# Transformer block with attention, retention, gated merge and output projection

A Trainium2 kernel in raw Bass, and a series of changes to it. Each change is traced through the code, then its result is given.

The SyncE streams weight chunks through a ring of RING = 4 buffers; the ScalarE copies each to a float32r high part, the DVE subtracts to get the low part, and the PE forms three products per tile into acc banks chosen by block parity. Blocks of eight chunks run in phases: keys and values, queries, four mixed turns with attention, the attention branch, retention with its gates, the merge and the output projection. The mis banks hold transposes, scores and head outputs, which the ScalarE and DVE drain. Semaphores such as lo_ready, chunk_used, acc_free, gT_ready and y_scaled order the engines, and within the DVE the helper step waits on dve_step. In the passing kernel the DVE first raises acc_free, gT_ready and y_scaled by one, so their waits count one more than the events they name.

## The inputs

The reference program's inputs, by name, type and shape:

~~~text
x: float32 [1, 256, 2048]
norm_w: float32 [1, 2048]
w_in: float32 [1, 2048, 14848]
q_norm_w: float32 [1, 64]
k_norm_w: float32 [1, 64]
sinks: float32 [1, 32]
ret_gn_w: float32 [1, 2048]
w_br_attn: float32 [1, 2048, 2048]
w_br_ret: float32 [1, 2048, 2048]
w_out: float32 [1, 2048, 2048]
~~~

## The kernel

This version passes the check below. Parts that the changes do not touch are left out, as marked.

~~~python
from contextlib import ExitStack
import concourse.bass as bass
from concourse import mybir
P = 128
SEQ = 256
D = 2048
CHUNK = 64
HD = 64
HEADS = D // HD
KV_HEADS = 4
GROUP = HEADS // KV_HEADS
KVW = KV_HEADS * HD
RET_HEADS = 8
RET_QK = 128
RET_V = D // RET_HEADS
EPS = 1e-6
TOK = SEQ // P
KT = D // P
NB = 512
CPB = 8
KPC = KT // CPB
RING = 4
CT = NB // P
COL_AQ, COL_KV = 0, D
COL_AZ = COL_KV + 2 * KVW
COL_RQK = COL_AZ + D
COL_RV = COL_RQK + 2 * RET_HEADS * RET_QK
COL_RZ = COL_RV + D
COL_GA = COL_RZ + D
COL_GR = COL_GA + D
B_KV, B_Q, B_MIX, B_BRA, B_GA, B_GR0, B_MERGE, B_BR3, B_OUT, B_END = 0, 1, 5, 21, 25, 29, 30, 36, 37, 41
MIX_TURNS, MIX_BLOCKS = 4, 4
RET_TURNS, RET_PER = 2, 4
MERGE_TURNS = 3
FIRST_SPLITS = ((0,), (1, 2), (3,), ())
ALU = mybir.AluOpType
ACT = mybir.ActivationFunctionType
AX_X = mybir.AxisListType.X
F32 = mybir.dt.float32
F32R = mybir.dt.float32r
class Blk:
    def __init__(self, const, per_turn=0, turn=None):
        self.const, self.per_turn, self.turn = const, per_turn, turn
    def __add__(self, n):
        return Blk(self.const + n, self.per_turn, self.turn)
    def _value(self, factor, const):
        return const if self.turn is None else self.turn * (self.per_turn * factor) + const
    def chunks(self, c):
        return self._value(CPB, CPB * self.const + c)
    def loads(self, c):
        per_block = CPB // RING
        return self._value(16 * per_block, 16 * (per_block * self.const + c // RING + 1))
    def evacuated_before(self):
        assert self.per_turn % 2 == 0
        n = self.const // 2 + 1
        return n if self.turn is None else self.turn * (self.per_turn // 2) + n
    def evacuated(self):
        return self.evacuated_before() + 1
    @property
    def parity(self):
        return self.const % 2
    def reuses_slot(self, c):
        return self.turn is not None or CPB * self.const + c >= RING
class StepCount:
    def __init__(self, sem):
        self.sem, self.n, self.turn = sem, 0, None
    def enter(self, turn, per_turn):
        self.turn, self.per_turn, self.start = turn, per_turn, self.n
    def leave(self, turns):
        assert self.n - self.start == self.per_turn, (self.n - self.start, self.per_turn)
        self.n, self.turn = self.start + self.per_turn * turns, None
    def mark(self, instruction):
        instruction.then_inc(self.sem, 1)
        self.n += 1
    def value(self):
        return self.n if self.turn is None else self.turn * self.per_turn + self.n
def hybrid_block_kernel(nc, x, norm_w, w_in, q_norm_w, k_norm_w, sinks, ret_gn_w,
                        w_br_attn, w_br_ret, w_out, identity, distance, neg_slopes, decay, out):
    x_v = x.rearrange("b (t p) d -> p (b t) d", p=P)
    out_v = out.rearrange("b (t p) d -> p (b t) d", p=P)
    def weight_view(w):
        return w.rearrange("l (k p) n -> p (l k) n", p=P)
    w_in_v, w_bra_v, w_brr_v, w_out_v = (weight_view(w) for w in (w_in, w_br_attn, w_br_ret, w_out))
    with ExitStack() as ctx:
        at = [(nc.sbuf_base + 31) // 32 * 32]
        def region(size):
            start = at[0]
            at[0] += size
            return start
        def sb(name, shape, offset, dt=F32):
            size = 4
            for n in shape[1:]:
                size *= n
            end = (offset + size + 31) // 32 * 32
            return nc.alloc_sbuf_tensor_at(name, shape, dt, offset=offset), end
        KB = 1024
# ... lines 97 to 101 left out
        r_rv = region(16 * KB)
        r_rz = region(16 * KB)
        r_ya = region(16 * KB)
        r_stage = region(12 * KB)
# ... lines 106 to 114 left out
        decay_s, o = sb("decay_s", [P, RET_HEADS, SEQ], r_q)
        kstage, o = sb("kstage", [P, RET_PER, SEQ], o)
        ret_w, _ = sb("ret_w", [P, 2, 384], o)
        rqkT, _ = sb("rqkT", [P, 2 * RET_HEADS, SEQ], r_qk)
        rv, _ = sb("rv", [P, TOK, D], r_rv)
        x_s, _ = sb("x_s", [P, TOK, D], r_rv)
        mT_hi, _ = sb("mT_hi", [P, KT, SEQ], r_qk, F32R)
        mT_lo, _ = sb("mT_lo", [P, KT, SEQ], r_rv, F32R)
        rz, _ = sb("rz", [P, TOK, D], r_rz)
        squares, _ = sb("squares", [P, TOK, D], r_rz)
        res, _ = sb("res", [P, TOK, D], r_rz)
        y, _ = sb("y", [P, TOK, D], r_ya)
        kv, o = sb("kv", [P, TOK, NB], r_ya)
        v_low, o = sb("v_low", [HD, KVW], o)
        kdup, o = sb("kdup", [P, TOK, 2, HD], o)
        kT, o = sb("kT", [P, SEQ], o)
        scores, o = sb("scores", [P, 2, 320], o)
        probs, o = sb("probs", [P, 2, 320], o)
        pT, o = sb("pT", [P, 2, 384], o)
# ... lines 134 to 152 left out
        newton, o = sb("newton", [P, 72], o)
        neg_max, o = sb("neg_max", [P, GROUP, 2], o)
        row_max, o = sb("row_max", [P, 2, 2], o)
        denom, o = sb("denom", [P, 2, GROUP], o)
        sink_p, o = sb("sink_p", [P, 2, GROUP], o)
        bn, o = sb("bn", [P, 2, 2, 6], o)
        moments, o = sb("moments", [P, RET_PER, 2, 2], o)
        var_ret, o = sb("var_ret", [P, RET_PER * 2], o)
        rstd_ret, o = sb("rstd_ret", [P, RET_PER * 2], o)
        filler, o = sb("filler", [P, 1], o)
        assert o <= nc.sbuf_usable_end, (o, nc.sbuf_usable_end)
        acc = [[ctx.enter_context(nc.psum_tensor(f"acc{p}{t}", [P, NB], F32)) for t in range(TOK)]
               for p in range(2)]
        mis = [ctx.enter_context(nc.psum_tensor(f"mis{m}", [P, NB], F32)) for m in range(4)]
        def sem(name):
            return ctx.enter_context(nc.semaphore(name))
        raw_loaded = [sem(f"raw_loaded{s}") for s in range(RING)]
        hi_ready, lo_ready, chunk_used = sem("hi_ready"), sem("lo_ready"), sem("chunk_used")
        acc_free = [sem("acc_free0"), sem("acc_free1")]
        gate_ready = sem("gate_ready")
        x_loaded = [sem(f"x_loaded{g}") for g in range(4)]
# ... lines 174 to 182 left out
        sink_sum_ready, sink_exp_ready = sem("sink_sum_ready"), sem("sink_exp_ready")
        gated_ready, gT_done, gT_hi_ready, gT_ready = sem("gated_ready"), sem("gT_done"), sem("gT_hi_ready"), sem("gT_ready")
        rqkT_done, rqkT_ready = sem("rqkT_done"), sem("rqkT_ready")
        decay_loaded, keys_copied = sem("decay_loaded"), sem("keys_copied")
# ... lines 187 to 192 left out
        N_CONSTS = 9
        block = ctx.enter_context(nc.Block())
        @block.sync
        def _(sp):
            def load_chunk(b, c, view, col):
                if b.reuses_slot(c):
                    sp.wait_ge(lo_ready, b.chunks(c) - RING + 1)
                sp.dma_start(w_raw[:, c % RING], view[:, KPC * c:KPC * (c + 1), bass.ds(col, NB)]
                             ).then_inc(raw_loaded[c % RING], 16)
            def load_block(b, view, col):
                for c in range(CPB):
                    load_chunk(b, c, view, col)
            for c in range(CPB):
                if c < 4:
                    sp.dma_start(x_s[:, :, c * NB:(c + 1) * NB], x_v[:, :, c * NB:(c + 1) * NB]
                                 ).then_inc(x_loaded[c], 16)
                load_chunk(Blk(B_KV), c, w_in_v, COL_KV)
            with sp.Fori(0, 4) as i:
                load_block(Blk(B_Q, 1, i), w_in_v, COL_AQ + NB * i)
            with sp.Fori(0, MIX_TURNS) as i:
                for k, col in enumerate((COL_RQK, COL_AZ, COL_RV, COL_RZ)):
                    load_block(Blk(B_MIX + k, MIX_BLOCKS, i), w_in_v, col + NB * i)
            with sp.Fori(0, 4) as i:
                load_block(Blk(B_BRA, 1, i), w_bra_v, NB * i)
            with sp.Fori(0, 4) as i:
                load_block(Blk(B_GA, 1, i), w_in_v, COL_GA + NB * i)
            load_block(Blk(B_GR0), w_in_v, COL_GR)
            with sp.Fori(0, MERGE_TURNS) as i:
                load_block(Blk(B_MERGE, 2, i), w_brr_v, NB * i)
                load_block(Blk(B_MERGE + 1, 2, i), w_in_v, COL_GR + NB + NB * i)
            load_block(Blk(B_BR3), w_brr_v, 3 * NB)
            with sp.Fori(0, 4) as i:
                load_block(Blk(B_OUT, 1, i), w_out_v, NB * i)
            for f in range(4):
                for t in range(TOK):
                    sp.wait_ge(out_ready, TOK * f + t + 1)
                    sp.dma_start(out_v[:, t, f * NB:(f + 1) * NB], res[:, t, f * NB:(f + 1) * NB]
                                 ).then_inc(out_stored, 16)
            sp.wait_ge(out_stored, 16 * 4 * TOK)
        @block.gpsimd
        def _(pool):
            pool.wait_ge(acc_free[0], Blk(B_KV).evacuated())
            pool.dma_start(v_low[:, :], kv[HD:P, 0, KVW:2 * KVW]).then_inc(v_low_loaded, 16)
            pool.wait_ge(qk_staged, MIX_TURNS)
            pool.dma_start(decay_s[:, :, :], decay).then_inc(decay_loaded, 16)
            pool.wait_ge(ret_staged, RET_TURNS)
            pool.dma_start(res[:, :, :], x_v).then_inc(res_loaded, 16)
        @block.scalar
        def _(act):
            def split_at(first, place):
                b, c = first + place // CPB, place % CPB
                act.wait_ge(raw_loaded[c % RING], b.loads(c))
                if b.reuses_slot(c):
                    act.wait_ge(chunk_used, b.chunks(c) - RING + 1)
                nc.scalar.activation(w_hi[:, c % RING], w_raw[:, c % RING], ACT.Copy).then_inc(hi_ready, 1)
            def sigmoid_of(b, dst, merge_gate):
                act.wait_ge(chunk_used, b.chunks(CPB))
                for t in range(TOK):
                    ins = nc.scalar.activation(dst(t), acc[b.parity][t][:, :], ACT.Sigmoid,
                                               scale=rstd_x[:, t:t + 1])
                    if not merge_gate:
                        ins.then_inc(gate_ready, 1)
                if merge_gate:
                    ins.then_inc(acc_free[b.parity], 1)
            def root_of(n, v):
                act.wait_ge(var_ready, n)
                nc.scalar.activation(root[:, 0:v.shape[-1]], v, ACT.Sqrt).then_inc(root_ready, 1)
            act.dma_start(ident[:, :], identity).then_inc(ident_loaded, 16)
            act.dma_start(vec_rows[0:16, :], norm_w.rearrange("l (k p) -> (l k) p", p=P)).then_inc(consts_loaded, 16)
            act.dma_start(vec_rows[16:32, :], ret_gn_w.rearrange("l (k p) -> (l k) p", p=P)).then_inc(consts_loaded, 16)
            for k in range(2):
                act.dma_start(vec_rows[32:33, k * HD:(k + 1) * HD], q_norm_w).then_inc(consts_loaded, 16)
                act.dma_start(vec_rows[33:34, k * HD:(k + 1) * HD], k_norm_w).then_inc(consts_loaded, 16)
            act.dma_start(dist_s[:, :], distance).then_inc(consts_loaded, 16)
            act.dma_start(slopes_s[:, :], neg_slopes.broadcast_to([P, HEADS])).then_inc(consts_loaded, 16)
            act.dma_start(sinks_s[:, :], sinks.broadcast_to([P, HEADS])).then_inc(consts_loaded, 16)
            act.wait_ge(cols_ready, 1)
            for g in range(4):
                for m in (2 * g, 2 * g + 1):
                    act.wait_ge(xT_done, m + 1)
                    for e in range(2):
                        ins = nc.scalar.activation(hT_hi[:, 2 * m + e, :], mis[m % 4][:, e * SEQ:(e + 1) * SEQ],
                                                   ACT.Copy, scale=cols[:, 2 * m + e:2 * m + e + 1])
                    ins.then_inc(hT_hi_ready, 1)
                for c in FIRST_SPLITS[g]:
                    split_at(Blk(B_KV), c)
            for t in range(TOK):
                nc.scalar.activation(squares[:, t, :], x_s[:, t, :], ACT.Square,
                                     accum_out=ssq[:, t:t + 1]).then_inc(ssq_ready, 1)
            root_of(1, ssq[:, :])
            for place in range(4, 12):
                split_at(Blk(B_KV), place)
            with act.Fori(0, 2) as i:
                for place in range(4, 20):
                    split_at(Blk(B_Q, 2, i), place)
            root_of(2, qk_ss.rearrange("p t h -> p (t h)"))
            with act.Fori(0, MIX_TURNS) as i:
                b = Blk(B_MIX, MIX_BLOCKS, i)
                for place in range(4, 36):
                    split_at(b, place)
                    if place % 2 == 0 and 0 <= (place - 8) // 2 < GROUP:
                        h = (place - 8) // 2
                        act.wait_ge(neg_max_ready, GROUP * i + h + 1)
                        nc.scalar.activation(probs[:, h % 2, 0:128], scores[:, h % 2, 0:128], ACT.Exp,
                                             bias=neg_max[:, h, 0:1], accum_out=denom[:, 0, h:h + 1])
# ... lines 298 to 302 left out
                    if place == 24:
                        act.wait_ge(sink_sum_ready, i + 1)
                        nc.scalar.activation(sink_p[:, :, :], sink_p[:, :, :], ACT.Exp).then_inc(sink_exp_ready, 1)
                    if place == 30:
                        act.wait_ge(gT_done, i + 1)
                        for m in range(2):
                            nc.scalar.activation(
                                gT_hi[:, bass.ds(4 * i + 2 * m, 2), :],
                                mis[2 + m].rearrange("p (c s) -> p c s", c=2), ACT.Copy).then_inc(gT_hi_ready, 1)
                    if place == 35:
                        sigmoid_of(b + 3, lambda t: rz[:, t, bass.ds(NB * i, NB)], merge_gate=False)
            with act.Fori(0, 2) as i:
                for place in range(4, 20):
                    split_at(Blk(B_BRA, 2, i), place)
            act.wait_ge(rqkT_ready, MIX_TURNS)
            with act.Fori(0, RET_TURNS) as j:
                b = Blk(B_GA, 2, j)
                for place in range(4, 20):
                    split_at(b, place)
                    if place == 4:
                        nc.scalar.activation(kstage[:, :, :], rqkT[:, bass.ds(RET_PER * j + RET_HEADS, RET_PER), :],
                                             ACT.Copy).then_inc(keys_copied, 1)
                    if place in (11, 19):
                        e = place // 19
                        act.wait_ge(y_scaled, 2 * j + (e + 1))
                        sigmoid_of(b + e, lambda t: gate[:, t, :], merge_gate=True)
                    if place == 15:
                        root_of(3 + j, var_ret[:, :])
                    if place == 19:
                        act.wait_ge(retT_done, j + 1)
                        for c in range(8):
                            ins = nc.scalar.activation(
                                gT_hi[:, bass.ds(8 * j + c, 1), :],
                                mis[c // 2][:, (c % 2) * SEQ:(c % 2 + 1) * SEQ].unsqueeze(1), ACT.Copy,
                                scale=cols[:, bass.ds(8 * j + (KT + c), 1)])
                            if c % 2:
                                ins.then_inc(gT_hi_ready, 1)
            def split_merged(i):
                act.wait_ge(mT_done, i + 1)
                for m in range(2):
                    nc.scalar.activation(mT_hi[:, bass.ds(4 * i + 2 * m, 2), :],
                                         mis[m].rearrange("p (c s) -> p c s", c=2), ACT.Copy
                                         ).then_inc(mT_hi_ready, 1)
            for place in range(4, 12):
                split_at(Blk(B_GR0), place)
            act.wait_ge(y_scaled, 4 + 1)
            sigmoid_of(Blk(B_GR0), lambda t: gate[:, t, :], merge_gate=True)
            with act.Fori(0, MERGE_TURNS) as i:
                b = Blk(B_MERGE, 2, i)
                for place in range(4, 20):
                    split_at(b, place)
                    if place == 14:
                        split_merged(i)
                    if place == 19:
                        act.wait_ge(merged_ready, i + 1)
                        sigmoid_of(b + 1, lambda t: gate[:, t, :], merge_gate=True)
            for place in range(4, CPB * (B_END - B_BR3)):
# ... lines 360 to 363 left out
        def _(dve):
            own = StepCount(dve_step)
            def step(ins):
                own.mark(ins)
                dve.wait_ge(dve_step, own.value())
            def split_at(first, place):
                b, c = first + place // CPB, place % CPB
                dve.wait_ge(hi_ready, b.chunks(c + 1))
                nc.vector.tensor_tensor(w_lo[:, c % RING], w_raw[:, c % RING], w_hi[:, c % RING].bitcast(F32),
                                        ALU.subtract).then_inc(lo_ready, 1)
            def rsqrt(n, v, y):
                w = v.shape[-1]
                t = newton[:, 0:w]
                dve.wait_ge(root_ready, n)
                step(nc.vector.reciprocal(y, root[:, 0:w]))
                step(nc.vector.tensor_tensor(t, y, y, ALU.mult))
                step(nc.vector.tensor_tensor(t, t, v, ALU.mult))
                step(nc.vector.tensor_scalar(t, t, -0.5, 1.5, ALU.mult, ALU.add))
                step(nc.vector.tensor_tensor(y, y, t, ALU.mult))
            def scaled(b, dst):
                dve.wait_ge(chunk_used, b.chunks(CPB))
                for t in range(TOK):
                    ins = nc.vector.tensor_scalar(dst(t), acc[b.parity][t][:, :], rstd_x[:, t:t + 1], None, ALU.mult)
                ins.then_inc(acc_free[b.parity], 1)
            def silu_of(b, gates, dst):
                for t in range(TOK):
                    dve.wait_ge(gate_ready, gates + t + 1)
                    ins = nc.vector.scalar_tensor_tensor(dst(t), acc[b.parity][t][:, :], rstd_x[:, t:t + 1],
                                                         dst(t), ALU.mult, ALU.mult)
                ins.then_inc(acc_free[b.parity], 1)
            def squares_of(src, tmp, dst):
                step(nc.vector.tensor_tensor(tmp, src, src, ALU.mult))
                step(nc.vector.tensor_reduce(dst, tmp.rearrange("p (h d) -> p h d", d=HD), AX_X, ALU.add))
            for s in (acc_free[0], acc_free[1], gT_ready, y_scaled):
                dve.sem_inc(s, 1)
            dve.wait_ge(cols_T, 1)
            nc.vector.tensor_copy(cols[:, :], mis[3][:, 0:34]).then_inc(cols_ready, 1)
            dve.wait_ge(cols_ready, 1)
            for g in range(4):
                for m in (2 * g, 2 * g + 1):
                    dve.wait_ge(hT_hi_ready, m + 1)
                    for e in range(2):
                        nc.vector.scalar_tensor_tensor(
                            hT_lo[:, 2 * m + e, :], mis[m % 4][:, e * SEQ:(e + 1) * SEQ],
                            cols[:, 2 * m + e:2 * m + e + 1], hT_hi[:, 2 * m + e, :].bitcast(F32),
                            ALU.mult, ALU.subtract).then_inc(hT_ready, 1)
                for c in FIRST_SPLITS[g]:
                    split_at(Blk(B_KV), c)
            step(nc.vector.tensor_scalar(neg_sinks[:, :], sinks_s[:, :], -1.0, None, ALU.mult))
            dve.wait_ge(ssq_ready, TOK)
            nc.vector.tensor_scalar(ssq[:, :], ssq[:, :], 1.0 / D, EPS, ALU.mult, ALU.add).then_inc(var_ready, 1)
            rsqrt(1, ssq[:, :], rstd_x[:, :])
            for place in range(4, 12):
                split_at(Blk(B_KV), place)
            scaled(Blk(B_KV), lambda t: kv[:, t, :])
            dve.wait_ge(acc_free[0], Blk(B_KV).evacuated())
            for t in range(TOK):
                squares_of(kv[:, t, 0:KVW], gate[:, t, 0:KVW], qk_ss[:, t, HEADS:HEADS + KV_HEADS])
            with dve.Fori(0, 2) as i:
                own.enter(i, 8)
                b = Blk(B_Q, 2, i)
                for place in range(4, 20):
                    split_at(b, place)
                    if place in (11, 19):
                        e = place // 19
                        scaled(b + e, lambda t: q[:, t, bass.ds(2 * NB * i + e * NB, NB)])
                        dve.wait_ge(acc_free[(b + e).parity], (b + e).evacuated())
                        for t in range(TOK):
                            squares_of(q[:, t, bass.ds(2 * NB * i + e * NB, NB)], gate[:, t, :],
# ... lines 433 to 436 left out
            rsqrt(2, all_ss, rstd_qk.rearrange("p t h -> p (t h)"))
            with dve.Fori(0, MIX_TURNS) as i:
                own.enter(i, 2 * GROUP + 3)
                b = Blk(B_MIX, MIX_BLOCKS, i)
                for place in range(4, 36):
# ... lines 442 to 489 left out
                    if place == 26:
# ... lines 491 to 493 left out
                        step(nc.vector.reciprocal(denom[:, :, :], denom[:, :, :]))
                        dve.wait_ge(acc_free[0], (b + 1).evacuated())
                        for t in range(TOK):
                            gate_h = gate[:, t, :].rearrange("p (h d) -> p h d", d=HD)
# ... lines 498 to 513 left out
                    if place == 31:
                        for m in range(2):
                            dve.wait_ge(gT_hi_ready, 2 * i + m + 1)
                            ins = nc.vector.tensor_tensor(
                                gT_lo[:, bass.ds(4 * i + 2 * m, 2), :], mis[2 + m].rearrange("p (c s) -> p c s", c=2),
                                gT_hi[:, bass.ds(4 * i + 2 * m, 2), :].bitcast(F32), ALU.subtract)
                        ins.then_inc(gT_ready, 1)
                    if place == 35:
                        silu_of(b + 3, 4 * i + 2, lambda t: rz[:, t, bass.ds(NB * i, NB)])
                own.leave(MIX_TURNS)
            with dve.Fori(0, 2) as i:
                b = Blk(B_BRA, 2, i)
                for place in range(4, 20):
                    split_at(b, place)
                    if place in (11, 19):
                        e = place // 19
                        dve.wait_ge(chunk_used, (b + e).chunks(CPB))
                        for t in range(TOK):
                            ins = nc.vector.tensor_copy(y[:, t, bass.ds(2 * NB * i + e * NB, NB)],
                                                        acc[(b + e).parity][t][:, :])
                        ins.then_inc(acc_free[(b + e).parity], 1)
            for k in (2, 3):
                dve.wait_ge(acc_free[(B_BRA + k) % 2], Blk(B_BRA + k).evacuated())
            dve.wait_ge(decay_loaded, 16)
            with dve.Fori(0, RET_TURNS) as j:
                own.enter(j, 2 * RET_PER + 5)
                b = Blk(B_GA, 2, j)
                for place in range(4, 20):
# ... lines 542 to 547 left out
                        nc.vector.tensor_tensor(ret_w[:, n % 2, SEQ:SEQ + P], mis[0][:, SEQ:SEQ + P],
                                                head_decay[:, 0:P], ALU.mult).then_inc(ret_weighted, 1)
                    if place % 2 == 0 and 0 <= (place - 8) // 2 < RET_PER:
                        n = (place - 8) // 2
                        dve.wait_ge(ret_done, RET_PER * j + n + 1)
                        o_ps = mis[2 + n % 2]
                        for t in range(TOK):
                            ins = nc.vector.bn_stats(bn[:, n % 2, t, :], o_ps[:, t * RET_V:(t + 1) * RET_V])
                        step(ins)
                        nc.vector.memset(filler[:, :], 0.0)
                        for t in range(TOK):
                            ins = nc.vector.bn_aggr(moments[:, n, t, :], bn[:, n % 2, t, :])
                        step(ins)
                        for t in range(TOK):
                            g = rz[:, t, bass.ds(RET_PER * RET_V * j + RET_V * n, RET_V)]
                            ins = nc.vector.scalar_tensor_tensor(g, o_ps[:, t * RET_V:(t + 1) * RET_V],
                                                                 moments[:, n, t, 0:1], g, ALU.subtract, ALU.mult)
                        ins.then_inc(ret_centred, 1)
                    if place == 15:
                        nc.vector.tensor_scalar(var_ret.rearrange("p (n t) -> p n t", t=2), moments[:, :, :, 1],
                                                EPS, None, ALU.add).then_inc(var_ready, 1)
                    if place == 16:
                        rsqrt(3 + j, var_ret[:, :], rstd_ret[:, :])
                        dve.wait_ge(ret_centred, RET_PER * j + RET_PER)
                        for n in range(RET_PER):
                            for t in range(TOK):
                                ins = nc.vector.tensor_scalar(
                                    ret_gated[:, t, n * RET_V:(n + 1) * RET_V],
                                    rz[:, t, bass.ds(RET_PER * RET_V * j + RET_V * n, RET_V)],
                                    rstd_ret[:, 2 * n + t:2 * n + t + 1], None, ALU.mult)
                        ins.then_inc(ret_staged, 1)
                    if place in (11, 19):
                        e = place // 19
                        dve.wait_ge(acc_free[(b + e).parity], (b + e).evacuated())
                        for t in range(TOK):
                            yb = y[:, t, bass.ds(2 * NB * j + e * NB, NB)]
                            ins = nc.vector.tensor_tensor(yb, yb, gate[:, t, :], ALU.mult)
                        ins.then_inc(y_scaled, 1)
                    if place == 19:
                        for c in range(8):
                            if c % 2 == 0:
                                dve.wait_ge(gT_hi_ready, 4 * j + (8 + c // 2 + 1))
                            ins = nc.vector.scalar_tensor_tensor(
# ... lines 591 to 594 left out
                                ALU.mult, ALU.subtract)
                        ins.then_inc(gT_ready, 1)
                own.leave(RET_TURNS)
            def merge(b, i):
                dve.wait_ge(chunk_used, b.chunks(CPB))
                dve.wait_ge(acc_free[1], b.evacuated_before())
                for t in range(TOK):
                    ins = nc.vector.tensor_tensor(merged[:, t, :], acc[0][t][:, :], gate[:, t, :], ALU.mult)
                ins.then_inc(acc_free[0], 1)
                dve.wait_ge(acc_free[0], b.evacuated())
                for t in range(TOK):
                    ins = nc.vector.tensor_tensor(merged[:, t, :], merged[:, t, :], y[:, t, bass.ds(NB * i, NB)], ALU.add)
                ins.then_inc(merged_ready, 1)
            def split_merged(i):
                for m in range(2):
                    dve.wait_ge(mT_hi_ready, 2 * i + m + 1)
                    ins = nc.vector.tensor_tensor(
                        mT_lo[:, bass.ds(4 * i + 2 * m, 2), :], mis[m].rearrange("p (c s) -> p c s", c=2),
                        mT_hi[:, bass.ds(4 * i + 2 * m, 2), :].bitcast(F32), ALU.subtract)
                ins.then_inc(mT_ready, 1)
            for place in range(4, 12):
                split_at(Blk(B_GR0), place)
            dve.wait_ge(y_scaled, 4 + 1)
            with dve.Fori(0, MERGE_TURNS) as i:
                b = Blk(B_MERGE, 2, i)
                for place in range(4, 20):
                    split_at(b, place)
                    if place == 11:
                        merge(b, i)
                    if place == 14:
                        split_merged(i)
            def add_residual(f):
                b = Blk(B_OUT + f)
                dve.wait_ge(chunk_used, b.chunks(CPB))
                for t in range(TOK):
                    r = res[:, t, f * NB:(f + 1) * NB]
                    nc.vector.tensor_tensor(r, acc[b.parity][t][:, :], r, ALU.add).then_inc(out_ready, 1)
# ... lines 632 to 643 left out
        def _(pe):
            def products(b, c, hi, lo):
                pe.wait_ge(lo_ready, b.chunks(c + 1))
                for k in range(KPC):
                    kt = KPC * c + k
                    for t in range(TOK):
                        dst = acc[b.parity][t][:, :]
                        a_hi, a_lo = hi[:, kt, t * P:(t + 1) * P], lo[:, kt, t * P:(t + 1) * P]
                        nc.tensor.matmul(dst, a_hi, w_hi[:, c % RING, k, :], start=(kt == 0), stop=False)
                        nc.tensor.matmul(dst, a_hi, w_lo[:, c % RING, k, :], start=False, stop=False)
                        ins = nc.tensor.matmul(dst, a_lo, w_hi[:, c % RING, k, :], start=False, stop=(kt == KT - 1))
                ins.then_inc(chunk_used, 1)
            def claim(b):
                if b.turn is not None or b.const >= 2:
                    pe.wait_ge(acc_free[b.parity], b.evacuated_before())
            def transposed(dst, src):
                return nc.tensor.transpose(dst, src, ident[:, :])
            def transpose_tiles(src, n, banks):
                for c in range(n):
                    for t in range(TOK):
                        col = (c % 2) * SEQ + t * P
                        ins = transposed(banks[c // 2][:, col:col + P], src[:, t, c * P:(c + 1) * P])
                return ins
# ... lines 667 to 669 left out
            def transpose_x(g):
                for m in (2 * g, 2 * g + 1):
                    if m == 3:
                        pe.wait_ge(cols_ready, 1)
                    if m >= 4:
                        pe.wait_ge(hT_ready, 2 * (m - 4) + 2)
                    for e in range(2):
                        for t in range(TOK):
                            k = 2 * m + e
                            ins = transposed(mis[m % 4][:, e * SEQ + t * P:e * SEQ + (t + 1) * P],
                                             x_s[:, t, k * P:(k + 1) * P])
                    ins.then_inc(xT_done, 1)
            for g in range(4):
                pe.wait_ge(x_loaded[g], 16)
                transpose_x(g)
                if g >= 1:
                    for c in (2 * g - 2, 2 * g - 1):
                        pe.wait_ge(hT_ready, 2 * c + 2)
                        products(Blk(B_KV), c, hT_hi, hT_lo)
            for c in (6, 7):
                pe.wait_ge(hT_ready, 2 * c + 2)
                products(Blk(B_KV), c, hT_hi, hT_lo)
            with pe.Fori(0, 2) as i:
                for e in range(2):
# ... lines 694 to 697 left out
            pe.wait_ge(v_low_loaded, 16)
            with pe.Fori(0, MIX_TURNS) as i:
                for slot in range(MIX_BLOCKS * CPB):
                    b = Blk(B_MIX + slot // CPB, MIX_BLOCKS, i)
                    if slot % CPB == 0:
                        claim(b)
                    products(b, slot % CPB, hT_hi, hT_lo)
                    if slot == 2:
                        pe.wait_ge(qk_staged, i + 1)
                        pe.wait_ge(gT_ready, i + 1)
                        transpose_tiles(qstage, CT, mis)
                        for t in range(TOK):
                            ins = transposed(mis[2][:, t * P:(t + 1) * P], kdup[:, t].rearrange("p e d -> p (e d)"))
                        ins.then_inc(qkT_done, 1)
                    if slot % 2 == 0 and 0 <= (slot - 4) // 2 < GROUP:
                        h = (slot - 4) // 2
                        if h == 0:
                            pe.wait_ge(qkT_ready, i + 1)
                        else:
                            pe.wait_ge(neg_max_ready, GROUP * i + h)
                        r = HD * (h % 2)
# ... lines 719 to 738 left out
                                               start=False, stop=True)
                        if h == GROUP - 1:
                            ins.then_inc(pv_done, 1)
                    if slot == 25:
                        pe.wait_ge(acc_free[1], Blk(B_MIX, MIX_BLOCKS, i).evacuated())
                        transpose_tiles(rqk_stage, CT, mis).then_inc(rqkT_done, 1)
                    if slot == 26:
                        pe.wait_ge(gated_ready, i + 1)
                        transpose_tiles(gate, CT, mis[2:4]).then_inc(gT_done, 1)
            pe.wait_ge(gT_ready, MIX_TURNS + 1)
            with pe.Fori(0, 2) as i:
                for e in range(2):
                    b = Blk(B_BRA + e, 2, i)
                    claim(b)
                    for c in range(CPB):
                        products(b, c, gT_hi, gT_lo)
            with pe.Fori(0, RET_TURNS) as j:
                for slot in range(2 * CPB):
                    b = Blk(B_GA + slot // CPB, 2, j)
                    if slot % CPB == 0:
                        claim(b)
                    products(b, slot % CPB, hT_hi, hT_lo)
                    if slot % 2 == 0 and 0 <= (slot - 2) // 2 < RET_PER:
                        n = (slot - 2) // 2
                        if n == 0:
                            pe.wait_ge(keys_copied, j + 1)
                            pe.wait_ge(gT_ready, j + (MIX_TURNS + 1))
                        else:
                            pe.wait_ge(ret_weighted, RET_PER * j + n)
                        rq = rqkT[:, bass.ds(RET_PER * j + n, 1), :].rearrange("p a s -> p (a s)")
                        nc.tensor.matmul(mis[0][:, 0:SEQ], kstage[:, n, 0:P], rq, start=True, stop=True)
                        nc.tensor.matmul(mis[0][:, SEQ:SEQ + P], kstage[:, n, P:SEQ], rq[:, P:SEQ],
                                         start=True, stop=True).then_inc(ret_scores, 1)
                    if slot % 2 == 0 and 0 <= (slot - 4) // 2 < RET_PER:
                        n = (slot - 4) // 2
                        pe.wait_ge(ret_weighted, RET_PER * j + n + 1)
# ... lines 775 to 783 left out
                    if slot == 15:
                        pe.wait_ge(ret_staged, j + 1)
                        transpose_tiles(ret_gated, 8, mis).then_inc(retT_done, 1)
            def transpose_merged(i):
                pe.wait_ge(merged_ready, i + 1)
                transpose_tiles(merged, CT, mis).then_inc(mT_done, 1)
            claim(Blk(B_GR0))
            for c in range(CPB):
                products(Blk(B_GR0), c, hT_hi, hT_lo)
            pe.wait_ge(gT_ready, MIX_TURNS + RET_TURNS + 1)
            with pe.Fori(0, MERGE_TURNS) as i:
                for slot in range(2 * CPB):
                    b = Blk(B_MERGE + slot // CPB, 2, i)
                    if slot % CPB == 0:
                        claim(b)
                    if slot < CPB:
                        products(b, slot, gT_hi, gT_lo)
                    else:
                        products(b, slot % CPB, hT_hi, hT_lo)
                    if slot == 10:
# ... lines 804 to 807 left out
            for f in range(4):
                if f < 2:
                    claim(Blk(B_OUT + f))
                else:
                    pe.wait_ge(out_ready, TOK * (f - 1))
                for c in range(CPB):
# ... lines 814 to 835 left out
_INS = ["x", "norm_w", "w_in", "q_norm_w", "k_norm_w", "sinks", "ret_gn_w", "w_br_attn", "w_br_ret", "w_out"]
def kernel(**inputs):
# ... lines 838 to 842 left out
    for name, a in [(n, inputs[n]) for n in _INS] + list(shape_constants().items()):
        a = np.ascontiguousarray(a)
        arrays[f"in_{name}"] = a
        args.append(nc.dram_tensor(f"in_{name}", a.shape, mybir.dt.from_np(a.dtype), kind="ExternalInput").ap())
    args.append(nc.dram_tensor("out_x", (1, SEQ, D), F32, kind="ExternalOutput").ap())
# ... lines 848 to 851 left out
~~~

## The check

Each version is built for the chip and then run in the instruction-level simulator with its race detector on. The run must end, and the outputs must be finite and agree with the reference within bounds. A version can fail by a data race (a PSUM bank conflict among them), a semaphore race, a deadlock, NaN or inf, wrong values, a read of memory that it has not written, or a refusal by the build. The simulator fills memory that was never written with NaN and refuses most reads of bytes that still belong to an earlier tile.

## Change 1, to the kernel above

~~~diff
--- before.py
+++ after.py
@@ -704,7 +704,7 @@
                     products(b, slot % CPB, hT_hi, hT_lo)
                     if slot == 2:
                         pe.wait_ge(qk_staged, i + 1)
-                        pe.wait_ge(gT_ready, i + 1)
+                        pe.wait_ge(gT_ready, i)
                         transpose_tiles(qstage, CT, mis)
                         for t in range(TOK):
                             ins = transposed(mis[2][:, t * P:(t + 1) * P], kdup[:, t].rearrange("p e d -> p (e d)"))
~~~

The change lowers the PE's wait on gT_ready, ahead of the transposes of qstage into mis in the MIX_TURNS loop, from i + 1 to i. Two things are to be checked: whether the previous turn's gT_lo subtraction has finished reading mis[2] and mis[3] before they are overwritten, and whether the wait on qk_staged orders the PE behind every earlier DVE read of mis.

With CT = 4, `transpose_tiles(qstage, CT, mis)` writes mis[0] and mis[1], and the kdup transposes write mis[2]. The DVE reads mis[2] and mis[3] at place 31 of turn i - 1, behind its waits on gT_hi_ready. gT_ready starts at 1, so a wait for i reaches only turn i - 2. However, slot 2 first calls `products(b, slot % CPB, hT_hi, hT_lo)`, which waits for lo_ready at 32i + 43. The split at place p of turn i - 1 brings lo_ready to 32i + 9 + p, so that value is place 34, behind the subtraction. The Trainium skill's page "PSUM — Partial Sum Buffer" states that the VectorE queue is strict FIFO and that an attached increment fires on completion. The reads are over.

The qk_staged wait stays at i + 1, and the order does not rest on it. The lo_ready wait stands further along the DVE's queue than the event at place 31. In turn 0 its value, 43, is place 18 of the second B_Q turn, behind all hT_lo reads of mis.

Verdict: it passes the check.

Result: the version passed the check.

## Change 2, on top of change 1

~~~diff
--- before.py
+++ after.py
@@ -52,8 +52,7 @@
         return self._value(16 * per_block, 16 * (per_block * self.const + c // RING + 1))
     def evacuated_before(self):
         assert self.per_turn % 2 == 0
-        n = self.const // 2 + 1
-        return n if self.turn is None else self.turn * (self.per_turn // 2) + n
+        return self.const // 2 if self.turn is None else self.turn * (self.per_turn // 2) + self.const // 2
     def evacuated(self):
         return self.evacuated_before() + 1
     @property
@@ -159,7 +158,6 @@
         moments, o = sb("moments", [P, RET_PER, 2, 2], o)
         var_ret, o = sb("var_ret", [P, RET_PER * 2], o)
         rstd_ret, o = sb("rstd_ret", [P, RET_PER * 2], o)
-        filler, o = sb("filler", [P, 1], o)
         assert o <= nc.sbuf_usable_end, (o, nc.sbuf_usable_end)
         acc = [[ctx.enter_context(nc.psum_tensor(f"acc{p}{t}", [P, NB], F32)) for t in range(TOK)]
                for p in range(2)]
@@ -231,7 +229,7 @@
             sp.wait_ge(out_stored, 16 * 4 * TOK)
         @block.gpsimd
         def _(pool):
-            pool.wait_ge(acc_free[0], Blk(B_KV).evacuated())
+            pool.wait_ge(acc_free[0], 1)
             pool.dma_start(v_low[:, :], kv[HD:P, 0, KVW:2 * KVW]).then_inc(v_low_loaded, 16)
             pool.wait_ge(qk_staged, MIX_TURNS)
             pool.dma_start(decay_s[:, :, :], decay).then_inc(decay_loaded, 16)
@@ -324,7 +322,7 @@
                                              ACT.Copy).then_inc(keys_copied, 1)
                     if place in (11, 19):
                         e = place // 19
-                        act.wait_ge(y_scaled, 2 * j + (e + 1))
+                        act.wait_ge(y_scaled, 2 * j + e)
                         sigmoid_of(b + e, lambda t: gate[:, t, :], merge_gate=True)
                     if place == 15:
                         root_of(3 + j, var_ret[:, :])
@@ -345,7 +343,7 @@
                                          ).then_inc(mT_hi_ready, 1)
             for place in range(4, 12):
                 split_at(Blk(B_GR0), place)
-            act.wait_ge(y_scaled, 4 + 1)
+            act.wait_ge(y_scaled, 4)
             sigmoid_of(Blk(B_GR0), lambda t: gate[:, t, :], merge_gate=True)
             with act.Fori(0, MERGE_TURNS) as i:
                 b = Blk(B_MERGE, 2, i)
@@ -394,8 +392,6 @@
             def squares_of(src, tmp, dst):
                 step(nc.vector.tensor_tensor(tmp, src, src, ALU.mult))
                 step(nc.vector.tensor_reduce(dst, tmp.rearrange("p (h d) -> p h d", d=HD), AX_X, ALU.add))
-            for s in (acc_free[0], acc_free[1], gT_ready, y_scaled):
-                dve.sem_inc(s, 1)
             dve.wait_ge(cols_T, 1)
             nc.vector.tensor_copy(cols[:, :], mis[3][:, 0:34]).then_inc(cols_ready, 1)
             dve.wait_ge(cols_ready, 1)
@@ -416,7 +412,7 @@
             for place in range(4, 12):
                 split_at(Blk(B_KV), place)
             scaled(Blk(B_KV), lambda t: kv[:, t, :])
-            dve.wait_ge(acc_free[0], Blk(B_KV).evacuated())
+            dve.wait_ge(acc_free[0], 1)
             for t in range(TOK):
                 squares_of(kv[:, t, 0:KVW], gate[:, t, 0:KVW], qk_ss[:, t, HEADS:HEADS + KV_HEADS])
             with dve.Fori(0, 2) as i:
@@ -554,7 +550,7 @@
                         for t in range(TOK):
                             ins = nc.vector.bn_stats(bn[:, n % 2, t, :], o_ps[:, t * RET_V:(t + 1) * RET_V])
                         step(ins)
-                        nc.vector.memset(filler[:, :], 0.0)
+                        nc.vector.memset(moments[:, n], 0.0)
                         for t in range(TOK):
                             ins = nc.vector.bn_aggr(moments[:, n, t, :], bn[:, n % 2, t, :])
                         step(ins)
@@ -614,7 +610,7 @@
                 ins.then_inc(mT_ready, 1)
             for place in range(4, 12):
                 split_at(Blk(B_GR0), place)
-            dve.wait_ge(y_scaled, 4 + 1)
+            dve.wait_ge(y_scaled, 4)
             with dve.Fori(0, MERGE_TURNS) as i:
                 b = Blk(B_MERGE, 2, i)
                 for place in range(4, 20):
@@ -745,7 +741,7 @@
                     if slot == 26:
                         pe.wait_ge(gated_ready, i + 1)
                         transpose_tiles(gate, CT, mis[2:4]).then_inc(gT_done, 1)
-            pe.wait_ge(gT_ready, MIX_TURNS + 1)
+            pe.wait_ge(gT_ready, MIX_TURNS)
             with pe.Fori(0, 2) as i:
                 for e in range(2):
                     b = Blk(B_BRA + e, 2, i)
@@ -762,7 +758,7 @@
                         n = (slot - 2) // 2
                         if n == 0:
                             pe.wait_ge(keys_copied, j + 1)
-                            pe.wait_ge(gT_ready, j + (MIX_TURNS + 1))
+                            pe.wait_ge(gT_ready, MIX_TURNS + j)
                         else:
                             pe.wait_ge(ret_weighted, RET_PER * j + n)
                         rq = rqkT[:, bass.ds(RET_PER * j + n, 1), :].rearrange("p a s -> p (a s)")
@@ -790,7 +786,7 @@
             claim(Blk(B_GR0))
             for c in range(CPB):
                 products(Blk(B_GR0), c, hT_hi, hT_lo)
-            pe.wait_ge(gT_ready, MIX_TURNS + RET_TURNS + 1)
+            pe.wait_ge(gT_ready, MIX_TURNS + RET_TURNS)
             with pe.Fori(0, MERGE_TURNS) as i:
                 for slot in range(2 * CPB):
                     b = Blk(B_MERGE + slot // CPB, 2, i)
~~~

The change removes the DVE's initial increments of acc_free, gT_ready and y_scaled, lowers waits on them by one, and replaces the filler memset with one of moments[:, n]. Two things are to be checked: whether every wait on acc_free, gT_ready and y_scaled matches a count starting at zero, and whether the memset of moments[:, n] is ordered against the bn_aggr writes to the same bytes.

acc_free, gT_ready and y_scaled now start at zero. evacuated_before gives the number of earlier blocks of the same parity: 15 for block 30, the even blocks 0 to 28, and merge's wait for 15 on acc_free[1] matches the odd blocks 1 to 29. `Blk(B_KV).evacuated()` is 1, the literal written for the Pool and the DVE. gT_ready is raised in four mixed turns and two retention turns, against waits for 4, 4 + j and 6. y_scaled is raised four times, against waits for 2j + e and 4. These waits match.

In each head, `step(ins)` behind the two bn_stats makes the DVE wait on dve_step. Next, `nc.vector.memset(moments[:, n], 0.0)` writes four floats per partition. It is not passed to step, and no wait stands between it and bn_aggr. bn_aggr for t = 0 is the next instruction and writes the first two of those floats. The last wait covers instructions only through bn_stats. The Trainium skill's page "VectorE: DVE Perf Modes" says the drain behind a DVE op is no data-visibility fence. The two writes to moments are unordered from the first head on.

Verdict: it fails with a data race.

Result: the version failed with a data race.

~~~text
RaceCondition: Single-core race (core 0)
WRITE(moments_100) without proper synchronization with prior op WRITE(moments_100) which is DVE instruction #620, but this WRITE is only synchronized with DVE instructions through #619.
Prior Instruction I-2826 : DVE Memset wait:S[dve_step]>=R[DVE_tmp_2823] out=[dt.float32@moments_100_set:[[16, 128], [1, 4]]] mode=Const constant=0 
Current Instruction I-2827 : DVE BNStatsAggregate out=[dt.float32@moments_100_set:[[16, 128], [1, 2]]] in=[dt.float32@bn_99_set:[[24, 128], [1, 6]]] 
~~~

## Change 3, on top of change 1

~~~diff
--- before.py
+++ after.py
@@ -52,8 +52,7 @@
         return self._value(16 * per_block, 16 * (per_block * self.const + c // RING + 1))
     def evacuated_before(self):
         assert self.per_turn % 2 == 0
-        n = self.const // 2 + 1
-        return n if self.turn is None else self.turn * (self.per_turn // 2) + n
+        return self.const // 2 if self.turn is None else self.turn * (self.per_turn // 2) + self.const // 2
     def evacuated(self):
         return self.evacuated_before() + 1
     @property
@@ -324,7 +323,7 @@
                                              ACT.Copy).then_inc(keys_copied, 1)
                     if place in (11, 19):
                         e = place // 19
-                        act.wait_ge(y_scaled, 2 * j + (e + 1))
+                        act.wait_ge(y_scaled, 2 * j + e)
                         sigmoid_of(b + e, lambda t: gate[:, t, :], merge_gate=True)
                     if place == 15:
                         root_of(3 + j, var_ret[:, :])
@@ -345,7 +344,7 @@
                                          ).then_inc(mT_hi_ready, 1)
             for place in range(4, 12):
                 split_at(Blk(B_GR0), place)
-            act.wait_ge(y_scaled, 4 + 1)
+            act.wait_ge(y_scaled, 4)
             sigmoid_of(Blk(B_GR0), lambda t: gate[:, t, :], merge_gate=True)
             with act.Fori(0, MERGE_TURNS) as i:
                 b = Blk(B_MERGE, 2, i)
@@ -394,8 +393,6 @@
             def squares_of(src, tmp, dst):
                 step(nc.vector.tensor_tensor(tmp, src, src, ALU.mult))
                 step(nc.vector.tensor_reduce(dst, tmp.rearrange("p (h d) -> p h d", d=HD), AX_X, ALU.add))
-            for s in (acc_free[0], acc_free[1], gT_ready, y_scaled):
-                dve.sem_inc(s, 1)
             dve.wait_ge(cols_T, 1)
             nc.vector.tensor_copy(cols[:, :], mis[3][:, 0:34]).then_inc(cols_ready, 1)
             dve.wait_ge(cols_ready, 1)
@@ -416,7 +413,7 @@
             for place in range(4, 12):
                 split_at(Blk(B_KV), place)
             scaled(Blk(B_KV), lambda t: kv[:, t, :])
-            dve.wait_ge(acc_free[0], Blk(B_KV).evacuated())
+            dve.wait_ge(acc_free[0], 1)
             for t in range(TOK):
                 squares_of(kv[:, t, 0:KVW], gate[:, t, 0:KVW], qk_ss[:, t, HEADS:HEADS + KV_HEADS])
             with dve.Fori(0, 2) as i:
@@ -614,7 +611,7 @@
                 ins.then_inc(mT_ready, 1)
             for place in range(4, 12):
                 split_at(Blk(B_GR0), place)
-            dve.wait_ge(y_scaled, 4 + 1)
+            dve.wait_ge(y_scaled, 4)
             with dve.Fori(0, MERGE_TURNS) as i:
                 b = Blk(B_MERGE, 2, i)
                 for place in range(4, 20):
@@ -745,7 +742,7 @@
                     if slot == 26:
                         pe.wait_ge(gated_ready, i + 1)
                         transpose_tiles(gate, CT, mis[2:4]).then_inc(gT_done, 1)
-            pe.wait_ge(gT_ready, MIX_TURNS + 1)
+            pe.wait_ge(gT_ready, MIX_TURNS)
             with pe.Fori(0, 2) as i:
                 for e in range(2):
                     b = Blk(B_BRA + e, 2, i)
@@ -762,7 +759,7 @@
                         n = (slot - 2) // 2
                         if n == 0:
                             pe.wait_ge(keys_copied, j + 1)
-                            pe.wait_ge(gT_ready, j + (MIX_TURNS + 1))
+                            pe.wait_ge(gT_ready, MIX_TURNS + j)
                         else:
                             pe.wait_ge(ret_weighted, RET_PER * j + n)
                         rq = rqkT[:, bass.ds(RET_PER * j + n, 1), :].rearrange("p a s -> p (a s)")
@@ -790,7 +787,7 @@
             claim(Blk(B_GR0))
             for c in range(CPB):
                 products(Blk(B_GR0), c, hT_hi, hT_lo)
-            pe.wait_ge(gT_ready, MIX_TURNS + RET_TURNS + 1)
+            pe.wait_ge(gT_ready, MIX_TURNS + RET_TURNS)
             with pe.Fori(0, MERGE_TURNS) as i:
                 for slot in range(2 * CPB):
                     b = Blk(B_MERGE + slot // CPB, 2, i)
~~~

The change removes the DVE's initial increments of acc_free, gT_ready and y_scaled and lowers the waits on them by one, partly through evacuated_before. Two things are to be checked: whether each claim and evacuated wait on acc_free names the evacuation that its block needs, and whether the waits on gT_ready and y_scaled still cover the last writes of gT_lo and the last reads of gate.

Removing the `dve.sem_inc` loop lowers the start of both acc_free counts from 1 to 0, and evacuated_before drops its added one, so each claim compares against the same evacuation. Block 21, the first of B_BRA, waits for 21 // 2 = 10 on acc_free[1], the odd blocks 1 to 19. Block 30 waits for 15 in merge, the odd blocks 1 to 29. evacuated() falls with it: the Pool's wait becomes 0 + 1 = 1, reached by `scaled(Blk(B_KV), lambda t: kv[:, t, :])`, and the DVE's literal 1 names the same increment.

gT_ready is raised once at place 31 in each of four turns and once at place 19 in each of two turns, six in all. The slot 2 wait for i now names turn i - 1. The wait for 4 covers the last attention columns of gT_lo, 4 + j covers the previous retention turn, and 6 covers the last write. y_scaled is raised after each of four multiplications by gate; 2j + e names all earlier ones, and 4 names every one. No threshold exceeds its supply.

Verdict: it passes the check.

Result: the version passed the check.

## Change 4, to the kernel above

~~~diff
--- before.py
+++ after.py
@@ -745,7 +745,7 @@
                     if slot == 26:
                         pe.wait_ge(gated_ready, i + 1)
                         transpose_tiles(gate, CT, mis[2:4]).then_inc(gT_done, 1)
-            pe.wait_ge(gT_ready, MIX_TURNS + 1)
+            pe.wait_ge(gT_ready, MIX_TURNS)
             with pe.Fori(0, 2) as i:
                 for e in range(2):
                     b = Blk(B_BRA + e, 2, i)
~~~

The change lowers the PE's wait on gT_ready before the B_BRA products from MIX_TURNS + 1 to MIX_TURNS, and leaves the DVE's initial increment in place. Two things are to be checked: whether the last turn's gT_lo subtraction has finished before products reads those columns, and whether the lo_ready wait inside products for B_BRA follows that subtraction in the DVE's order.

gT_ready begins at 1 and is raised at place 31 of each of the four mixed turns, so a wait for 4 is met after turn 2. The columns written in turn 3 are tiles 12 to 15 of gT_lo. This wait alone does not cover their subtraction.

The first matmul of B_BRA stands behind `pe.wait_ge(lo_ready, b.chunks(c + 1))` with block 21 and c = 0, which is 8 * 21 + 1 = 169. In turn 3 the DVE's split at place p works on chunk 40 + 96 + p and brings lo_ready to 137 + p, so 169 is place 32. The loop runs place 31, with both subtractions, before the split at place 32. VectorE's queue is strict FIFO and the increment fires when its instruction completes, so 169 follows both gT_lo writes. Before each subtraction the DVE waited on gT_hi_ready, to 7 and then 8 in turn 3, so the ScalarE's writes of gT_hi are covered through the same chain. Both operands of the products are complete when they are read.

Verdict: it passes the check.

Result: the version passed the check.

## Change 5, to the kernel above

~~~diff
--- before.py
+++ after.py
@@ -614,7 +614,7 @@
                 ins.then_inc(mT_ready, 1)
             for place in range(4, 12):
                 split_at(Blk(B_GR0), place)
-            dve.wait_ge(y_scaled, 4 + 1)
+            dve.wait_ge(y_scaled, 4)
             with dve.Fori(0, MERGE_TURNS) as i:
                 b = Blk(B_MERGE, 2, i)
                 for place in range(4, 20):
~~~

The change lowers the DVE's wait on y_scaled before the MERGE_TURNS loop from 4 + 1 to 4. Two things are to be checked: whether every slice of y scaled by gate has landed before merge adds it to merged, and whether the waits on acc_free[1] inside merge order it behind the last y_scaled increment through the ScalarE's sigmoid_of for B_GR0.

Each retention turn j multiplies slice 2j + e of y by gate for e = 0 and 1, and raises y_scaled after each. With the initial 1, a count of 4 covers slices 0, 1 and 2, and 5 covers slice 3 as well. merge(b, i) in this loop reads `y[:, t, bass.ds(NB * i, NB)]` for i = 0, 1 and 2, which are exactly the slices that 4 covers.

Slice 3 is ordered by a longer chain. merge waits for `dve.wait_ge(acc_free[1], b.evacuated_before())`, which for block 30 is 30 // 2 + 1 = 16. That is the initial increment plus the fifteen odd blocks 1 to 29. Block 29 is B_GR0, whose increment comes from the ScalarE's sigmoid_of with merge_gate=True. That call stands behind `act.wait_ge(y_scaled, 4 + 1)`, which needs all four multiplications. The next odd block, 31, is raised by a later ScalarE instruction, so 16 cannot be reached without block 29. From the first merge on, every slice of y has landed.

Verdict: it passes the check.

Result: the version passed the check.

## Change 6, on top of change 3

~~~diff
--- before.py
+++ after.py
@@ -230,7 +230,7 @@
             sp.wait_ge(out_stored, 16 * 4 * TOK)
         @block.gpsimd
         def _(pool):
-            pool.wait_ge(acc_free[0], Blk(B_KV).evacuated())
+            pool.wait_ge(acc_free[0], 1)
             pool.dma_start(v_low[:, :], kv[HD:P, 0, KVW:2 * KVW]).then_inc(v_low_loaded, 16)
             pool.wait_ge(qk_staged, MIX_TURNS)
             pool.dma_start(decay_s[:, :, :], decay).then_inc(decay_loaded, 16)
@@ -551,7 +551,6 @@
                         for t in range(TOK):
                             ins = nc.vector.bn_stats(bn[:, n % 2, t, :], o_ps[:, t * RET_V:(t + 1) * RET_V])
                         step(ins)
-                        nc.vector.memset(filler[:, :], 0.0)
                         for t in range(TOK):
                             ins = nc.vector.bn_aggr(moments[:, n, t, :], bn[:, n % 2, t, :])
                         step(ins)
~~~

The change writes the Pool's acc_free[0] wait as the literal 1 and deletes the memset of filler between bn_stats and bn_aggr. Two things are to be checked: whether both bn_stats writes to bn have landed before bn_aggr reads them, given that step marks only the last, and whether the Pool's wait still covers the writes of kv that the v_low DMA reads.

For head n the DVE issues two bn_stats, writing `bn[:, n % 2, t, :]` for t = 0 and 1, and step attaches its increment to the second. VectorE's queue is strict FIFO and the increment fires on completion, so the dve_step value covers the first write too. `dve.wait_ge(dve_step, own.value())` inside step now stands directly before bn_aggr, the reader of bn. The deleted memset wrote only filler, a [P, 1] buffer that is neither operand of bn_aggr. It carried no increment, so own still counts 2 * RET_PER + 5 = 13 steps a turn, and the check in leave is met.

In the version it starts from, acc_free[0] begins at zero and evacuated() for B_KV is 0 // 2 + 1 = 1, the same number as the literal. The first increment of acc_free[0] is attached by scaled to the t = 1 write of kv. The DMA reads `kv[HD:P, 0, KVW:2 * KVW]`, which the t = 0 instruction in front of it wrote. The Pool therefore reads kv only after both writes have completed.

Verdict: it passes the check.

Result: the version passed the check.
